# A change to a kernel

A Trainium2 kernel in Tile for eight cores. Each change is traced through the code before it is run; then its result is given, and at the end why.

## The inputs

From the reference program:

~~~python
D_MODEL = 1024
BATCH = 1
SEQ = 256
DEPTH = 2
GRID_W = 64
CTX_LEN = 256
D_FF = 2816
FFN_RES = 0.5
N_MOD = 9
RMS_EPS = 1e-6
NA_HEADS = 8
NA_HEAD_DIM = 64
NA_WIDTH = NA_HEADS * NA_HEAD_DIM
NA_KH = 8
NA_KW = 16
SC_WIDTH = D_MODEL // 2
AB_IN = 3 * NA_WIDTH + 3 * SC_WIDTH
AB_OUT = NA_WIDTH + SC_WIDTH
HY_WIDTH = D_MODEL
HY_EMB = 33
HY_BANDS = (HY_EMB - 1) // 2
HY_FFN = 64
HY_TARGET = 1e-2
HY_FAST_PCT = 0.3
HY_SLOW_PCT = 1.5
N_EVEN = (DEPTH + 1) // 2
N_ODD = DEPTH // 2
kernel_name = 'hybrid_na_shortconv_hyena_dit'
_drawn_inputs = setup_float32
def setup_float32(seed: int = 0) -> dict:
    key = jax.random.key(0)
    ks = jax.random.split(key, 26)
    f32 = jnp.float32
    nrm = lambda k, shape: jax.random.normal(k, shape, f32)
    lin = lambda k, shape, fan_in: nrm(k, shape) * fan_in ** -0.5
    return {
        'x': nrm(ks[0], (BATCH, SEQ, D_MODEL)),
        'c': nrm(ks[1], (BATCH, D_MODEL)),
        'ctx': nrm(ks[2], (BATCH, CTX_LEN, D_MODEL)),
        'c_ctx': nrm(ks[3], (D_MODEL,)),
        'w_mod': 0.5 * lin(ks[4], (DEPTH, D_MODEL, N_MOD * D_MODEL), D_MODEL),
        'b_mod': 0.02 * nrm(ks[5], (DEPTH, N_MOD * D_MODEL)),
        'norm_g': 1.0 + 0.05 * nrm(ks[6], (DEPTH, 6, D_MODEL)),
        'ffn_w_gate': lin(ks[7], (DEPTH, 2, D_MODEL, D_FF), D_MODEL),
        'ffn_w_up': lin(ks[8], (DEPTH, 2, D_MODEL, D_FF), D_MODEL),
        'ffn_w_down': lin(ks[9], (DEPTH, 2, D_FF, D_MODEL), D_FF),
        'ab_w_in': lin(ks[10], (N_EVEN, D_MODEL, AB_IN), D_MODEL),
        'na_rpb': 0.1 * nrm(ks[11], (N_EVEN, NA_HEADS, 2 * NA_KH - 1, 2 * NA_KW - 1)),
        'sc_conv_w': lin(ks[12], (N_EVEN, 3, SC_WIDTH), 3),
        'ab_w_out': lin(ks[13], (N_EVEN, AB_OUT, D_MODEL), AB_OUT),
        'hy_w_in': lin(ks[14], (N_ODD, D_MODEL, 3 * HY_WIDTH), D_MODEL),
        'hy_short_w': lin(ks[15], (N_ODD, 3, 3 * HY_WIDTH), 3),
        'hy_f_w1': lin(ks[16], (N_ODD, HY_EMB, HY_FFN), HY_EMB),
        'hy_f_b1': 0.02 * nrm(ks[17], (N_ODD, HY_FFN)),
        'hy_f_w2': lin(ks[18], (N_ODD, HY_FFN, HY_FFN), HY_FFN),
        'hy_f_b2': 0.02 * nrm(ks[19], (N_ODD, HY_FFN)),
        'hy_f_w3': lin(ks[20], (N_ODD, HY_FFN, HY_FFN), HY_FFN),
        'hy_f_b3': 0.02 * nrm(ks[21], (N_ODD, HY_FFN)),
        'hy_f_w4': lin(ks[22], (N_ODD, HY_FFN, 2 * HY_WIDTH), HY_FFN),
        'hy_sin_freq': 1.0 + 0.1 * nrm(ks[23], (N_ODD, HY_FFN)),
        'hy_bias': 0.5 * nrm(ks[24], (N_ODD, HY_WIDTH)),
        'hy_w_out': lin(ks[25], (N_ODD, HY_WIDTH, D_MODEL), HY_WIDTH),
    }
def setup_float32(seed=0):
    import zlib
    import numpy as np
    out = dict(_drawn_inputs(seed))
    spreads = {}
    factors = {'na_rpb': 31.813,
     'hy_f_b1': 5.879,
     'hy_f_b2': 5.167,
     'hy_f_b3': 6.319,
     'ctx': 8.0,
     'c_ctx': 5.461}
    for name, (base, spread) in spreads.items():
        noise = np.random.default_rng([zlib.crc32(name.encode()), seed]).standard_normal(out[name].shape)
        drawn = base * np.exp(spread * noise) if base else spread * noise
        out[name] = __import__('jax').numpy.asarray(drawn.astype(out[name].dtype))
    for name, factor in factors.items():
        out[name] = (out[name] * factor).astype(out[name].dtype)
    return out
def setup_inputs():
    return {k: jnp.asarray(v).astype(jnp.bfloat16) for k, v in setup_float32(0).items()}
~~~

## The kernel

This version passes the check below. Parts that the changes do not touch are left out, as marked.

~~~python
import math
import ml_dtypes
import numpy as np
import concourse.bass as bass
from concourse import mybir
BF = mybir.dt.bfloat16
F32 = mybir.dt.float32
ALU = mybir.AluOpType
AF = mybir.ActivationFunctionType
AX = mybir.AxisListType
GROUPS = [list(range(8))]
R8 = ("core_a", "core_b", "hbm")
D = 1024
EPS = 1e-6
CH = ((0, 128), (128, 128), (256, 96))
def input_shard_spec():
# ... lines 17 to 24 left out
        "sc_conv_w": (None, None, R8),
        "hy_bias": (None, R8),
        "hy_w_out": (None, R8, None),
    }
def _constants():
# ... lines 30 to 36 stand in the diff
    qc = 63 - p % 64
    start = np.clip(qc - 8, 0, 48)
    kc = np.arange(64)
# ... lines 40 to 50 left out
    bands = np.linspace(1e-4, 15, 16)[None, :]
    z = np.concatenate([t, np.cos(bands * w), -np.sin(bands * w)], axis=-1).astype(np.float32).T
    deltas = np.abs(np.linspace(math.log(1e-2) / 1.5, math.log(1e-2) / 0.3, 1024)).astype(np.float32).reshape(1, 1024)
# ... lines 54 to 65 stand in the diff
    with es:
        W = es.enter_context(tc.sbuf_pool(name="wts", bufs=1))
        P = es.enter_context(tc.sbuf_pool(name="work", bufs=2))
        PS = es.enter_context(tc.psum_pool(name="ps", bufs=2))
        def ps(tag, dt=F32):
            return PS.tile([128, 512] if dt == F32 else [128, 1024], dt, tag=tag, name="ps_" + tag)
        NOSYNC = mybir.DependencyInfo(mybir.DependencyClass.NoSync, mybir.DependencyReason.DATA)
        SYNC = mybir.DependencyInfo(mybir.DependencyClass.Sync, mybir.DependencyReason.DATA)
        big = []
        def after(inst, dep, info=NOSYNC):
            tc.add_manual_dep(inst.ins, dep.ins.name, info, reason="order")
        def dma(out, in_):
# ... lines 78 to 136 stand in the diff
                dma(out=own[(i * 2 + h) * 16 : (i * 2 + h) * 16 + 16, :], in_=ins[nm][0, bass.ds(pid * 16 + h * 128, 16), :])
        wab = W.tile([128, 8, 6, 64], BF, name="wab")
        for slot, piece in enumerate((0, 4, 1, 5, 2, 3)):
            bulk(out=wab[:, :, slot, :], in_=ins["ab_w_in"][0, :, bass.ds(pid * 64 + piece * 512, 64)].rearrange("(k p) n -> p k n", p=128))
        late = W.tile([128, 2304], BF, name="late")
        bulk(out=late[:], in_=c_late[:, :])
# ... lines 143 to 147 left out
        for qr in range(4):
            src = bass.AP(rpb.tensor if hasattr(rpb, "tensor") else rpb, (7 - qr) * 31 + 15 - 63, [[1, 64], [31, 4], [1, 64]])
            dma(out=raw[(qr % 2) * 64 : (qr % 2) * 64 + 64, qr // 2, :, :], in_=src)
        scw = W.tile([128, 3], BF, name="scw")
        dma(out=scw[64:128, :], in_=ins["sc_conv_w"][0].rearrange("k p -> p k"))
        wo = W.tile([128, 1024], BF, name="wo")
        bulk(out=wo[0:64, :], in_=ins["ab_w_out"][0, bass.ds(pid * 64, 64), :])
        bulk(out=wo[64:128, :], in_=ins["ab_w_out"][0, bass.ds(pid * 64 + 512, 64), :])
# ... lines 156 to 164 left out
        w4 = W.tile([64, 2, 128], BF, name="w4")
# ... lines 166 to 170 left out
        hyb = W.tile([1, 128], BF, name="hyb")
        dma(out=hyb[:], in_=ins["hy_bias"][:, :])
        delr = W.tile([128, 128], F32, name="delr")
        dma(out=delr[:], in_=c_del[0, bass.ds(pid * 128, 128)].partition_broadcast(128))
        negt = W.tile([128, 2], F32, name="negt")
        dma(out=negt[:], in_=c_negt[:, :])
        why = W.tile([128, 8, 3, 128], BF, name="why")
        for s in range(3):
            bulk(out=why[:, :, s, :], in_=ins["hy_w_in"][0, :, bass.ds(pid * 128 + s * 1024, 128)].rearrange("(k p) n -> p k n", p=128))
        who = W.tile([128, 1024], BF, name="who")
# ... lines 181 to 191 stand in the diff
            return v.unsqueeze(2).to_broadcast([128, v.shape[1], n])
        def exchange(kind, dst, src, pattern, stream):
            with tc.collective(replica_groups=GROUPS, shared_outs=[dst], sems=1, stream=stream) as cc:
                inc = cc.remote_dma_broadcast_einops(dst, src, remote_sem=cc.sems[0], **{kind: pattern})
                cc.wait_inc(cc.sems[0], inc, acquire=[dst])
# ... lines 197 to 201 left out
        class ModGroup:
            def __init__(self, l, parts, ncol, stream):
                self.l, self.parts, self.ncol, self.stream = l, parts, ncol, stream
                self.lo, self.hi = parts[0][0], parts[-1][1]
                self.nb = (self.hi - self.lo) * 8
            def mm(self):
                l, nb, ncol = self.l, self.nb, self.ncol
                pm = ps("m")
                pmv = pm[:, 0 : nb * 2].rearrange("p (j c) -> p j c", c=2)
                for p0, p1 in self.parts:
                    for j in range((p1 - p0) * 8):
                        T.matmul(pmv[:, (p0 - self.lo) * 8 + j, :], wm[l, p0][:, j * 128 : j * 128 + 128], sc[:], start=True, stop=True)
                part = P.tile([128, ncol, nb], F32, tag="part", name=f"part{l}{self.lo}")
                V.tensor_copy(out=part[:], in_=pmv[:, :, 0:ncol].rearrange("p j c -> p c j"))
                self.allp = P.tile([128, 8, ncol * nb], F32, tag="allp", name=f"allp{l}{self.lo}")
                exchange("repeat", self.allp[:], part[:].rearrange("p c j -> p (c j)"), "R p f -> S p R f", self.stream)
            def reduce(self):
                l, nb, ncol = self.l, self.nb, self.ncol
                tot = W.tile([128, ncol, nb], F32, name=f"tot{l}{self.lo}")
                V.tensor_reduce(out=tot[:].rearrange("p c j -> p (c j)"), in_=self.allp[:].rearrange("p r f -> p f r"), axis=AX.X, op=ALU.add)
                V.tensor_add(out=tot[:], in0=tot[:], in1=bmT[:, l, self.lo * 8 : self.hi * 8].unsqueeze(1).to_broadcast([128, ncol, nb]))
                for c in range(ncol):
                    for i in range(self.lo, self.hi):
                        mod[l, i, c] = tot[:, c, (i - self.lo) * 8 : (i - self.lo + 1) * 8]
        def vec_a(l, gi, i, c):
            t = W.tile([128, 8], F32, name=f"va{l}{i}{c}")
            V.scalar_tensor_tensor(out=t[:], in0=mod[l, i, c], scalar=1.0, in1=g_(l, gi), op0=ALU.add, op1=ALU.mult)
            return t
        def vec_w(l, gi, i, c, f):
# ... lines 231 to 296 stand in the diff
                self.sg = P.tile([128, 384], F32, name="sg")
                self.a = P.tile([128, 384], BF, name="act")
            def mm(self, dst, w, chunks):
                for c in chunks:
                    o, m = CH[c]
                    for kb in range(8):
                        T.matmul(dst[:m, c * 128 : c * 128 + 128], w[:, kb, o : o + m], self.hv(kb), start=(kb == 0), stop=(kb == 7))
            def U(self, chunks):
# ... lines 305 to 322 stand in the diff
            def D(self):
                w = wd[self.l, self.f]
                return down([(w[:m, c, :], self.a[:m, c * 128 : c * 128 + 128]) for c, (o, m) in enumerate(CH)], self.stream)
        class Chain:
            def __init__(self, recv, key, w, a, b, stream, last=False):
# ... lines 328 to 340 stand in the diff
                    T.matmul(pm[:, 0:16], ones, sq[:, b, :], start=(b == 0), stop=(b == 7))
                r = P.tile([128, 16], F32, name="rn")
                S.activation(out=r[:], in_=pm[:, 0:16], func=AF.Ln, bias=epst[:])
# ... lines 344 to 362 stand in the diff
            def S2(self):
                h = P.tile([128, 8, 16], BF, name="hsend")
                r2 = self.sums(self.sq2)
                V.tensor_mul(out=self.xa[:], in0=self.xa[:], in1=r2)
                V.tensor_add(out=h[:], in0=self.xa[:], in1=bc(self.b, 16))
                self.send(h)
            def send(self, h):
                self.hall = P.tile([128, 8, 8, 16], BF, tag="hall", name="hall", bufs=5)
                exchange("repeat", self.hall[:], h[:], "R p b t -> S p R b t", self.stream)
            def hv(self, kb):
# ... lines 373 to 406 stand in the diff
            junk = P.tile([128, 1024], BF, tag="k2", name="junk", bufs=4)
            src = xt[k // 2][:, k % 2, :]
            if eng == "act":
                S.activation(out=junk[:], in_=src, func=AF.Square, accum_out=ssq[:, k : k + 1])
# ... lines 411 to 530 stand in the diff
            pv = ps("m", BF)
            T.transpose(pv[:, 0:64], vt[:], ident[:64, :64])
            V.tensor_copy(out=vv[:, blk, :], in_=pv[:, 0:64])
        def inproj(h):
            hv = chx[h].hv
            p1, p2, p3 = ps("g"), ps("u"), ps("y")
# ... lines 537 to 540 left out
        def inproj_evac(h, p1, p2, p3):
            sl = slice(h * 128, h * 128 + 128)
            S.activation(out=gct[64:128, sl], in_=p1[64:128, 0:128], func=AF.Copy)
            S.activation(out=qT[:, sl], in_=p1[0:64, 0:128], func=AF.Copy, scale=0.125)
            V.tensor_copy(out=kT[:, sl], in_=p2[0:64, 0:128])
# ... lines 546 to 565 stand in the diff
        b3 = mod[0, 6, 0]
        w3 = vec_w(0, 5, 8, 0, 0.5)
        cat = W.tile([128, 256], BF, name="cat")
# ... lines 569 to 574 left out
        for h in range(2):
            p = ps("y")
            sl = slice(h * 128, h * 128 + 128)
# ... lines 578 to 591 left out
        for h in range(2):
            sc_ps = scp[h]
            sl = slice(h * 128, h * 128 + 128)
            T.matmul(sc_ps[:, 256:512], qT[:, sl], kT[:, 256:512], start=True, stop=True)
            nm = P.tile([128, 1], F32, name="nm")
            V.tensor_reduce(out=nm[:], in_=sc_ps[:], axis=AX.X, op=ALU.max, negate=True)
            pr = P.tile([128, 512], BF, name="pr")
# ... lines 599 to 601 left out
        recv = {}
        for h in range(2):
            pr, sm = prs[h]
            sl = slice(h * 128, h * 128 + 128)
# ... lines 606 to 617 stand in the diff
            V.tensor_copy(out=cat[0:64, sl], in_=po[0:64, 0:128])
            recv[h] = down([(wo[:], cat[:, sl])], ST[h])
# ... lines 620 to 626 stand in the diff
        def filt_mm(jb):
            pf = ps("m")
            T.matmul(pf[:, 0:256], hd[:, jb * 128 : jb * 128 + 128], w4f[:], start=True, stop=True)
            win = P.tile([128, 128], F32, name="win", bufs=1)
            S.activation(out=win[:], in_=delr[:], func=AF.Exp, scale=negt[:, jb : jb + 1])
# ... lines 632 to 641 stand in the diff
            pk = ps("m")
            pkv = pk[:].rearrange("p (q c) -> p q c", q=4)
            for q in range(4):
                src = fA if q < 2 else fB
                for jb in range(2):
# ... lines 647 to 654 stand in the diff
            psw = ps("m", BF)
# ... lines 656 to 670 stand in the diff
        f = [Ffn(ch[h].hv, 0, 1, ST[h]) for h in range(2)]
        r0 = run(f[0])
        m3.reduce()
        a4 = vec_a(1, 0, 1, 0)
        b4 = mod[1, 0, 0]
# ... lines 676 to 682 left out
        c0 = Chain(r0, (0, 0), w3[:], a4[:], b4, "A")
        r1 = run(f[1], c0)
        c1 = Chain(r1, (0, 1), w3[:], a4[:], b4, "B")
# ... lines 686 to 688 left out
        c0 = Chain(r0, (0, 0), w4v[:], a5[:], b5, "A")
        filt_mm(1)
        r1 = run(f[1], c0)
        c1 = Chain(r1, (0, 1), w4v[:], a5[:], b5, "B")
# ... lines 693 to 700 stand in the diff
                pi = ps(tag)
                for kb in range(8):
# ... lines 703 to 705 left out
        def hy_evac(h, ps3):
            for s, pi in enumerate(ps3):
                dst = pp[:, s, 1 + h * 128 : 129 + h * 128]
                if s == 1:
                    V.tensor_copy(out=dst, in_=pi[:, 0:128])
# ... lines 711 to 721 stand in the diff
        for s, tag in ((1, "u"), (2, "y"), (0, "g")):
            pc = ps(tag)
# ... lines 724 to 727 left out
        S.activation(out=x1s[:], in_=cv[1][:, 0:256], func=AF.Copy)
        uu = W.tile([128, 256], BF, name="uu")
        V.tensor_mul(out=uu[:], in0=cv[2][:, 0:256], in1=x1s[:])
        x0s = W.tile([128, 256], F32, name="x0s")
        S.activation(out=x0s[:], in_=cv[0][:, 0:256], func=AF.Copy)
        pt = ps("m", BF)
# ... lines 734 to 736 left out
        V.tensor_copy(out=uT[:], in_=pt[:, 0:256].rearrange("p (h c) -> p h c", h=2))
        pu = ps("g")
        puv = pu[:].rearrange("p (q c) -> p q c", q=4)
# ... lines 740 to 746 stand in the diff
        V.tensor_mul(out=PB[:], in0=puv, in1=KB[:])
        zz = W.tile([128, 256], BF, name="zz")
        recv = {}
        for h in range(2):
            sl = slice(h * 128, h * 128 + 128)
# ... lines 752 to 760 left out
        r0 = run(f[0])
        c0 = Chain(r0, (0, 0), w6[:], None, None, "A", last=True)
# ... lines 763 to 778 stand in the diff
        output(1, c1)
~~~

## The check

Each version is built for the chip and then run in the instruction-level simulator with its race detector on. The run must end, and the outputs must be finite and agree with the reference within bounds. A version can fail by a data race, a semaphore race, a deadlock, NaN or inf, wrong values, a read of memory that it has not written, or a refusal by the build. The simulator fills memory that was never written with NaN and refuses most reads of bytes that still belong to an earlier tile. Tile gives a tile its slot at its first write; tiles of one tag take their slots in the order in which the code first writes them, while other ready work may be reordered; a deadlock over slots is found when the kernel is built.

## Change 1, to the kernel above

~~~diff
--- before.py
+++ after.py
@@ -30,7 +30,7 @@
     p = np.arange(128)
     early = np.zeros((128, 256), np.float32)
     early[:, :128] = np.eye(128)
-    early[:, 128:] = 1.0 / D
+    early[:, 128:256] = 1.0 / D
     late = np.zeros((128, 128 + 128 + 2048), np.float32)
     qrev = (p // 64) * 64 + 63 - p % 64
     late[p, qrev] = 1.0
@@ -54,12 +54,13 @@
     negt = -t.astype(np.float32).reshape(2, 128).T.copy()
     bf = lambda a: np.ascontiguousarray(a).astype(ml_dtypes.bfloat16)
     f = lambda a: np.ascontiguousarray(a).astype(np.float32)
-    return bf(early), bf(late), f(z), f(deltas), f(negt)
+    early = np.concatenate([bf(early).view(np.float32), np.pad(f(z), ((0, 95), (0, 0)))], axis=1)
+    return early, bf(late), f(deltas), f(negt)
 def kernel(tc, ins, outs):
     nc = tc.nc
     out = outs[0]
     V, S, T = nc.vector, nc.scalar, nc.tensor
-    c_early, c_late, c_z, c_del, c_negt = [nc.inline_tensor(a, name=n) for n, a in zip(("k_early", "k_late", "k_z", "k_del", "k_negt"), _constants())]
+    c_early, c_late, c_del, c_negt = [nc.inline_tensor(a, name=n) for n, a in zip(("k_early", "k_late", "k_del", "k_negt"), _constants())]
     pid = nc.partition_id()
     from contextlib import ExitStack
     es = ExitStack()
@@ -78,59 +79,62 @@
             return nc.sync.dma_start(out=out, in_=in_)
         def bulk(out, in_):
             d = dma(out, in_)
-            if len(big) >= 2:
-                after(d, big[-2], SYNC)
+            depth = 3 if len(big) < 12 else 2
+            if len(big) >= depth:
+                after(d, big[-depth], SYNC)
             big.append(d)
-        sched = tc.manual_schedule(engines={mybir.EngineType.PE, mybir.EngineType.Activation, mybir.EngineType.DVE, mybir.EngineType.SP})
+        sched = tc.manual_schedule(engines={mybir.EngineType.PE, mybir.EngineType.Activation, mybir.EngineType.DVE, mybir.EngineType.SP, mybir.EngineType.Pool})
         es.enter_context(sched)
-        G_ = nc.gpsimd
+        pre_le = S.preload_act_table_set("natural_log_exp_and_others")
         cc_t = W.tile([128, 2], BF, name="cc_t")
         dma(out=cc_t[:, 0:1], in_=ins["c"].rearrange("o p -> p o"))
         wm = {}
-        def load_mod(l, p0, p1):
+        def load_mod(l, p0, p1, pieces=2):
             t = wm[l, p0] = P.tile([128, 3072], BF, name="wm", bufs=3)[:, 0 : (p1 - p0) * 1024]
-            n = (p1 - p0) * 512
-            for i in range(2):
+            n = (p1 - p0) * 1024 // pieces
+            for i in range(pieces):
                 bulk(out=t[:, i * n : (i + 1) * n], in_=ins["w_mod"][l, :, p0 * 1024 + i * n : p0 * 1024 + (i + 1) * n])
-        zt = W.tile([33, 256], F32, name="zt")
-        S.dma_start(out=zt[:], in_=c_z[:, :])
-        fw = {}
-        for nm, r in (("1", 33), ("2", 64), ("3", 64)):
-            fw[nm] = W.tile([r, 64], BF, name="fw" + nm)
-            S.dma_start(out=fw[nm][:], in_=ins["hy_f_w" + nm][0])
-        pre_silu = S.preload_act_table_set("silu_and_others")
-        load_mod(0, 0, 2)
+        load_mod(0, 0, 2, 1)
+        xt = [P.tile([128, 2, 1024], BF, tag="xt", name=n) for n in ("xt", "ct")]
+        bulk(out=xt[0][:, 0], in_=ins["x"][0, 0:128])
         dma(out=cc_t[:, 1:2], in_=ins["c_ctx"].rearrange("(p o) -> p o", o=1))
-        big.clear()
-        early = W.tile([128, 256], BF, name="early")
-        dma(out=early[:], in_=c_early[:, :])
+        early32 = W.tile([128, 384], F32, name="early")
+        dma(out=early32[:], in_=c_early[:, :])
+        early = early32[:, 0:128].bitcast(BF)
         ident, ones = early[:, 0:128], early[:, 128:256]
-        xt = [P.tile([128, 2, 1024], BF, tag="xt", name=n) for n in ("xt", "ct")]
-        for h in range(2):
-            bulk(out=xt[0][:, h], in_=ins["x"][0, h * 128 : h * 128 + 128])
         bmr = W.tile([72, 2, 128], BF, name="bmr")
         dma(out=bmr[:], in_=ins["b_mod"].rearrange("l (j p) -> j l p", p=128))
         ngr = W.tile([96, 128], BF, name="ngr")
         dma(out=ngr[:], in_=ins["norm_g"].rearrange("l i (b p) -> (l i b) p", p=128))
-        fb = W.tile([64, 4], BF, name="fb")
-        for i, nm in enumerate(("hy_f_b1", "hy_f_b2", "hy_f_b3", "hy_sin_freq")):
-            dma(out=fb[:, i : i + 1], in_=ins[nm].rearrange("o p -> p o"))
         wg, wu, wd = {}, {}, {}
+        def load_w(store, nm, key, l, f):
+            t = store[l, f] = W.tile([128, 8, 352], BF, name=f"{nm}{l}{f}")
+            src = ins[key][l, f].rearrange("(k p) n -> p k n", p=128)
+            for i in range(2):
+                bulk(out=t[:, 4 * i : 4 * i + 4], in_=src[:, 4 * i : 4 * i + 4])
         def load_gu(l, f):
-            for store, nm, key in ((wg, "wg", "ffn_w_gate"), (wu, "wu", "ffn_w_up")):
-                t = store[l, f] = W.tile([128, 8, 352], BF, name=f"{nm}{l}{f}")
-                src = ins[key][l, f].rearrange("(k p) n -> p k n", p=128)
-                for i in range(2):
-                    bulk(out=t[:, 4 * i : 4 * i + 4], in_=src[:, 4 * i : 4 * i + 4])
+            load_w(wg, "wg", "ffn_w_gate", l, f)
+            load_w(wu, "wu", "ffn_w_up", l, f)
         def load_d(l, f):
             t = wd[l, f] = W.tile([128, 3, 1024], BF, name=f"wd{l}{f}")
             bulk(out=t[:, 0:2, :], in_=ins["ffn_w_down"][l, f, 0:256].rearrange("(k p) n -> p k n", p=128))
             bulk(out=t[0:96, 2, :], in_=ins["ffn_w_down"][l, f, 256:352])
-        load_gu(0, 0)
-        load_mod(0, 2, 5)
+        load_w(wg, "wg", "ffn_w_gate", 0, 0)
+        bulk(out=xt[0][:, 1], in_=ins["x"][0, 128:256])
+        fw = {}
+        for nm, r in (("1", 33), ("2", 64), ("3", 64)):
+            fw[nm] = W.tile([r, 64], BF, name="fw" + nm)
+        dma(out=fw["1"][:], in_=ins["hy_f_w1"][0])
+        load_w(wu, "wu", "ffn_w_up", 0, 0)
+        fb = W.tile([64, 4], BF, name="fb")
+        for i, nm in enumerate(("hy_sin_freq", "hy_f_b1", "hy_f_b2", "hy_f_b3")):
+            dma(out=fb[:, (i + 3) % 4 : (i + 3) % 4 + 1], in_=ins[nm].rearrange("o p -> p o"))
+        for nm in ("2", "3"):
+            dma(out=fw[nm][:], in_=ins["hy_f_w" + nm][0])
         load_d(0, 0)
         for h in range(2):
             bulk(out=xt[1][:, h], in_=ins["ctx"][0, h * 128 : h * 128 + 128])
+        load_mod(0, 2, 5)
         own = P.tile([64, 1024], BF, name="own", bufs=1)
         for i, nm in enumerate(("x", "ctx")):
             for h in range(2):
@@ -181,11 +185,14 @@
         bulk(out=who[:], in_=ins["hy_w_out"][0])
         load_gu(1, 1)
         load_d(1, 1)
-        tables = {"silu": pre_silu}
         epst = W.tile([128, 1], F32, name="epst")
         V.memset(epst[:], EPS)
-        c43 = W.tile([128, 1], F32, name="c43")
-        V.memset(c43[:], 43.0)
+        warm = W.tile([128, 512], BF, name="warm")
+        V.memset(warm[:], 0.0)
+        def fill(n, cols=512):
+            p = ps("y")
+            for i in range(n):
+                T.matmul(p[:, 0:cols], warm[:, 0:128], warm[:, 0:cols], start=True, stop=True)
         I32 = mybir.dt.int32
         ST = ("A", "B")
         def bc(v, n):
@@ -231,66 +238,55 @@
             t = W.tile([128, 8], F32, name=f"vw{l}{i}{c}")
             V.scalar_tensor_tensor(out=t[:], in0=mod[l, i, c], scalar=f, in1=g_(l, gi), op0=ALU.mult, op1=ALU.mult)
             return t
-        def newton(sl, i):
-            v = W.tile([128, 2], F32, name=f"nv{i}")
-            it = W.tile([128, 2], I32, name=f"ni{i}")
-            yi = W.tile([128, 2], I32, name=f"ny{i}")
-            V.tensor_scalar(out=v[:], in0=ssq[:, sl], scalar1=1.0 / D, scalar2=EPS, op0=ALU.mult, op1=ALU.add)
-            V.tensor_single_scalar(out=it[:], in_=v[:].bitcast(I32), scalar=1, op=ALU.logical_shift_right)
-            V.tensor_scalar(out=yi[:], in0=it[:], scalar1=-1.0, scalar2=float(0x5F3759DF), op0=ALU.mult, op1=ALU.add)
-            y = yi[:].bitcast(F32)
-            for n in range(3):
-                t1 = W.tile([128, 2], F32, name=f"nt{i}{n}")
-                V.tensor_mul(out=t1[:], in0=y, in1=y)
-                V.scalar_tensor_tensor(out=t1[:], in0=t1[:], scalar=-0.5, in1=v[:], op0=ALU.mult, op1=ALU.mult)
-                dst = rr[:, sl] if n == 2 else W.tile([128, 2], F32, name=f"nz{i}{n}")[:]
-                V.scalar_tensor_tensor(out=dst, in0=t1[:], scalar=1.5, in1=y, op0=ALU.add, op1=ALU.mult)
-                y = dst
-        fbf = W.tile([64, 4], F32, name="fbf")
-        fbq = W.tile([64, 3], F32, name="fbq")
+        def rstd(k0, k1):
+            S.activation(out=rr[:, k0:k1], in_=ssq[:, k0:k1], func=AF.Ln, bias=epst[:], scale=1.0 / D)
+            S.activation(out=rr[:, k0:k1], in_=rr[:, k0:k1], func=AF.Exp, scale=-0.5)
+        MAGIC = 1.5 * 2.0**23
+        fbq = W.tile([64, 4], F32, name="fbq")
         fwf = {}
-        for nm, r in (("1", 33), ("2", 64), ("3", 64)):
-            fwf[nm] = W.tile([r, 64], F32, name="fwf" + nm)
-            G_.tensor_copy(out=fwf[nm][:], in_=fw[nm][:])
-        MAGIC = 1.5 * 2.0**23
-        filt = {"hd": zt}
+        filt = {}
+        def filter_prep():
+            for nm, r in (("1", 33), ("2", 64), ("3", 64)):
+                fwf[nm] = W.tile([r, 64], F32, name="fwf" + nm)
+                V.tensor_copy(out=fwf[nm][:], in_=fw[nm][:])
+            V.tensor_scalar(out=fbq[:, 3:4], in0=fb[:, 3:4], scalar1=1.0 / (2 * math.pi), scalar2=None, op0=ALU.mult)
+            V.tensor_scalar(out=fbq[:, 0:3], in0=fb[:, 0:3], scalar1=fbq[:, 3:4], scalar2=None, op0=ALU.mult)
         def filter_mm(i):
             nm = str(i + 1)
             filt["ph"] = ph = ps("m")
-            T.matmul(ph[0:64, 0:256], fwf[nm][:], filt["hd"][:], start=True, stop=True)
+            hd_ = early32[0:33, 128:384] if i == 0 else filt["hd"][:]
+            T.matmul(ph[0:64, 0:256], fwf[nm][:], hd_, start=True, stop=True)
         def filter_arg(i):
-            ar = W.tile([64, 256], F32, name="ar")
-            S.activation(out=ar[:], in_=filt["ph"][0:64, 0:256], func=AF.Identity, scale=fbf[:, 3:4], bias=fbq[:, i : i + 1])
-            kk = W.tile([64, 256], F32, name="kk")
-            G_.tensor_scalar(out=kk[:], in0=ar[:], scalar1=1.0 / (2 * math.pi), scalar2=MAGIC, op0=ALU.mult, op1=ALU.add)
-            G_.tensor_scalar(out=kk[:], in0=kk[:], scalar1=MAGIC, scalar2=-2 * math.pi, op0=ALU.subtract, op1=ALU.mult)
-            G_.tensor_add(out=ar[:], in0=ar[:], in1=kk[:])
-            G_.tensor_scalar(out=ar[:], in0=ar[:], scalar1=3.14159, scalar2=-3.14159, op0=ALU.min, op1=ALU.max)
+            ar = P.tile([64, 256], F32, name="ar", bufs=1)
+            V.tensor_scalar(out=ar[:], in0=filt["ph"][0:64, 0:256], scalar1=fbq[:, 3:4], scalar2=fbq[:, i : i + 1], op0=ALU.mult, op1=ALU.add)
+            kk = P.tile([64, 256], F32, name="kk", bufs=1)
+            V.tensor_scalar(out=kk[:], in0=ar[:], scalar1=MAGIC, scalar2=MAGIC, op0=ALU.add, op1=ALU.subtract)
+            V.tensor_sub(out=ar[:], in0=ar[:], in1=kk[:])
             filt["ar"] = ar
         def filter_sin(i):
             filt["hd"] = W.tile([64, 256], F32, name=f"hd{i}")
-            S.activation(out=filt["hd"][:], in_=filt["ar"][:], func=AF.Sin)
+            S.activation(out=filt["hd"][:], in_=filt["ar"][:], func=AF.Sin, scale=6.283185)
         PIECES = ((128, 0, 256), (96, 256, 384))
-        def evac(send, y, half):
-            src = y[:].rearrange("p (b s t) -> p b s t", b=4, s=8)
-            dst = send[:, :, half * 4 : half * 4 + 4, :].rearrange("p s b t -> p b s t")
-            S.activation(out=dst[:, 0:2], in_=src[:, 0:2], func=AF.Copy)
-            V.tensor_copy(out=dst[:, 2:4], in_=src[:, 2:4])
-        def down(pairs, stream, mid=None):
+        def down(pairs, stream):
             send = P.tile([128, 8, 8, 16], BF, name="send")
-            for half in range(2):
-                y = ps("y")
-                for b4 in range(4):
-                    b = half * 4 + b4
+            for tag, b0, b1, eng in (("y", 0, 4, "act"), ("y", 4, 6, "dve"), ("u", 6, 8, "act")):
+                y = ps(tag)
+                for b in range(b0, b1):
                     for i, (w, a) in enumerate(pairs):
-                        T.matmul(y[:, b4 * 128 : b4 * 128 + 128], w[:, b * 128 : b * 128 + 128], a, start=(i == 0), stop=(i == len(pairs) - 1))
-                evac(send, y, half)
+                        T.matmul(y[:, (b - b0) * 128 : (b - b0) * 128 + 128], w[:, b * 128 : b * 128 + 128], a, start=(i == 0), stop=(i == len(pairs) - 1))
+                src = y[:, 0 : (b1 - b0) * 128].rearrange("p (b s t) -> p b s t", b=b1 - b0, s=8)
+                dst = send[:, :, b0:b1, :].rearrange("p s b t -> p b s t")
+                if eng == "act":
+                    S.activation(out=dst, in_=src, func=AF.Copy)
+                else:
+                    V.tensor_copy(out=dst, in_=src)
             recv = P.tile([128, 8, 8, 16], BF, name="recv", bufs=3)
             exchange("rearrange", recv[:], send[:], "R p S b t -> S p R b t", stream)
             return recv
         class Ffn:
             def __init__(self, hv, l, f, stream, table=None):
                 self.hv, self.l, self.f, self.stream, self.table = hv, l, f, stream, table
+                self.t = {}
             def G(self):
                 self.g = ps("g")
                 self.mm(self.g, wg[self.l, self.f], (0, 1, 2))
@@ -305,18 +301,22 @@
                 if 0 in chunks:
                     self.u = ps("u")
                 self.mm(self.u, wu[self.l, self.f], chunks)
-            def silu(self, i):
+            def e(self, i):
                 m, lo, hi = PIECES[i]
                 gs = self.g[:m, lo:hi]
                 if self.table == "silu":
                     S.activation(out=self.sg[:m, lo:hi], in_=gs, func=AF.Silu)
                     return
-                t = P.tile([128, 256], F32, name="silt")[:m, 0 : hi - lo]
-                S.activation(out=t, in_=gs, func=AF.Relu, bias=c43[:m])
-                S.activation(out=t, in_=t, func=AF.Exp, bias=c43[:m], scale=-1.0)
+                t = self.t[i] = P.tile([128, 256], F32, name="silt")[:m, 0 : hi - lo]
+                S.activation(out=t, in_=gs, func=AF.Exp, scale=-1.0)
+                V.tensor_scalar_min(out=t, in0=t, scalar1=3.0e38)
+            def lx(self, i):
+                t = self.t[i]
                 S.activation(out=t, in_=t, func=AF.Ln, bias=1.0)
                 S.activation(out=t, in_=t, func=AF.Exp, scale=-1.0)
-                V.tensor_mul(out=self.sg[:m, lo:hi], in0=gs, in1=t)
+            def sgm(self, i):
+                m, lo, hi = PIECES[i]
+                V.tensor_mul(out=self.sg[:m, lo:hi], in0=self.g[:m, lo:hi], in1=self.t[i])
             def act(self, i):
                 m, lo, hi = PIECES[i]
                 V.tensor_mul(out=self.a[:m, lo:hi], in0=self.u[:m, lo:hi], in1=self.sg[:m, lo:hi])
@@ -328,13 +328,14 @@
                 self.recv, self.key, self.w, self.a, self.b, self.stream, self.last = recv, key, w, a, b, stream, last
             def R(self):
                 yp = ps("m")
-                yv = yp[:, 0:128].rearrange("p (b t) -> p b t", b=8)
+                yv = self.yv = yp[:, 0:128].rearrange("p (b t) -> p b t", b=8)
                 for s in range(8):
                     T.matmul(yv, ident, self.recv[:, s], start=(s == 0), stop=(s == 7))
+            def R2(self):
                 self.sq = P.tile([128, 8, 16], BF, name="sq")
-                S.activation(out=self.sq[:], in_=yv, func=AF.Square)
+                S.activation(out=self.sq[:], in_=self.yv, func=AF.Square)
                 self.yw = P.tile([128, 8, 16], F32, name="yw")
-                V.tensor_mul(out=self.yw[:], in0=yv, in1=bc(self.w, 16))
+                V.tensor_mul(out=self.yw[:], in0=self.yv, in1=bc(self.w, 16))
             def sums(self, sq):
                 pm = ps("m")
                 for b in range(8):
@@ -344,19 +345,21 @@
                 S.activation(out=r[:], in_=r[:], func=AF.Exp, scale=-0.5)
                 return r[:].unsqueeze(1).to_broadcast([128, 8, 16])
             def S1(self):
-                r = self.sums(self.sq)
-                V.tensor_mul(out=self.yw[:], in0=self.yw[:], in1=r)
+                self.r1 = self.sums(self.sq)
+            def M(self):
+                V.tensor_mul(out=self.yw[:], in0=self.yw[:], in1=self.r1)
                 xn = P.tile([128, 8, 16], F32, name="xnew", bufs=4)
+                if self.last:
+                    h = P.tile([128, 8, 16], BF, name="hsend")
+                    V.tensor_add(out=h[:], in0=self.yw[:], in1=res[self.key])
+                    self.send(h)
+                    return
                 V.tensor_add(out=xn[:], in0=self.yw[:], in1=res[self.key])
                 res[self.key] = xn[:]
-                if self.last:
-                    h = P.tile([128, 8, 16], BF, name="hsend")
-                    V.tensor_copy(out=h[:], in_=xn[:])
-                    self.send(h)
-                    return
+                self.xn = xn
+            def A(self):
                 self.xa = P.tile([128, 8, 16], F32, name="xa")
-                V.tensor_mul(out=self.xa[:], in0=xn[:], in1=bc(self.a, 16))
-                self.xn = xn
+                V.tensor_mul(out=self.xa[:], in0=self.xn[:], in1=bc(self.a, 16))
             def Q(self):
                 self.sq2 = P.tile([128, 8, 16], BF, name="sq2")
                 S.activation(out=self.sq2[:], in_=self.xn[:], func=AF.Square)
@@ -373,34 +376,48 @@
                 return self.hall[:, :, kb, :]
         def run(F, C=None):
             F.G()
+            F.e(0)
+            F.lx(0)
             if C:
                 C.R()
-            F.silu(0)
+                C.R2()
+            F.sgm(0)
+            F.e(1)
             F.U((0,))
             if C:
                 C.S1()
+                C.M()
+            F.lx(1)
             F.U((1, 2))
-            F.silu(1)
+            F.act(0)
             if C and not C.last:
                 C.Q()
-            F.act(0)
+            F.sgm(1)
             F.act(1)
             if C and not C.last:
+                C.A()
                 C.S2()
             return F.D()
         def chain_all(C):
             C.R()
+            C.R2()
             C.S1()
+            C.M()
             if not C.last:
                 C.Q()
+                C.A()
                 C.S2()
+        fill(7)
         sc = W.tile([128, 2], BF, name="sc")
-        S.activation(out=sc[:], in_=cc_t[:], func=AF.Silu)
-        filter_mm(0)
+        ct_ = W.tile([128, 2], F32, name="ct_")
+        S.activation(out=ct_[:], in_=cc_t[:], func=AF.Exp, scale=-1.0)
+        V.tensor_scalar_min(out=ct_[:], in0=ct_[:], scalar1=3.0e38)
+        S.activation(out=ct_[:], in_=ct_[:], func=AF.Ln, bias=1.0)
+        S.activation(out=ct_[:], in_=ct_[:], func=AF.Exp, scale=-1.0)
+        V.tensor_mul(out=sc[:], in0=ct_[:], in1=cc_t[:])
         m0 = ModGroup(0, [(0, 2)], 2, "A")
         m0.mm()
-        G_.tensor_copy(out=fbf[:], in_=fb[:])
-        G_.tensor_mul(out=fbq[:], in0=fbf[:, 0:3], in1=fbf[:, 3:4].to_broadcast([64, 3]))
+        fill(4)
         ssq = W.tile([128, 4], F32, name="ssq")
         rr = W.tile([128, 4], F32, name="rr")
         def stat(k, eng):
@@ -411,120 +428,139 @@
             else:
                 V.scalar_tensor_tensor(out=junk[:], in0=src, scalar=1.0, in1=src, op0=ALU.mult, op1=ALU.mult, accum_out=ssq[:, k : k + 1])
         stat(0, "act")
-        stat(1, "dve")
-        filter_arg(0)
+        rstd(0, 1)
         pt = ps("m", BF)
         for l in range(2):
             T.transpose(pt[:, l * 72 : l * 72 + 72], bmr[:, l, :], ident[:72, :72])
         T.transpose(pt[:, 144:240], ngr[:], ident[:96, :96])
-        newton(slice(0, 2), 0)
         xns = {}
-        def scale_x(k, eng):
+        def scale_x(k):
             xn = xns[k] = P.tile([128, 1024], BF, tag="k2", name="xn", bufs=4)
-            eng.tensor_scalar(out=xn[:], in0=xt[k // 2][:, k % 2, :], scalar1=rr[:, k : k + 1], scalar2=None, op0=ALU.mult)
+            V.tensor_scalar(out=xn[:], in0=xt[k // 2][:, k % 2, :], scalar1=rr[:, k : k + 1], scalar2=None, op0=ALU.mult)
         xT = {}
-        def transposes(k):
-            xT[k] = ps("g" if k % 2 == 0 else "u", BF)
-            for b in range(8):
-                T.transpose(xT[k][:, b * 128 : b * 128 + 128], xns[k][:, b * 128 : b * 128 + 128], ident)
+        XB = ((0, 5), (5, 8))
+        def transposes(k, tags):
+            xT[k] = [ps(t, BF) for t in tags]
+            for p, (lo, hi) in zip(xT[k], XB):
+                for b in range(lo, hi):
+                    T.transpose(p[:, (b - lo) * 128 : (b - lo) * 128 + 128], xns[k][:, b * 128 : b * 128 + 128], ident)
         h0 = {}
-        def modulate(k, nact):
+        def modulate(k):
             ht = h0[k] = P.tile([128, 8, 128], BF, tag="hall", name=f"h0{k}", bufs=5)
             c = k // 2
-            for b in range(8):
-                src, sv, bv = xT[k][:, b * 128 : b * 128 + 128], a1[c][:, b : b + 1], b1[c][:, b : b + 1]
-                if b % 8 >= 8 - nact:
-                    S.activation(out=ht[:, b, :], in_=src, func=AF.Identity, scale=sv, bias=bv)
-                else:
-                    V.tensor_scalar(out=ht[:, b, :], in0=src, scalar1=sv, scalar2=bv, op0=ALU.mult, op1=ALU.add)
-        scale_x(0, V)
-        scale_x(1, V)
-        transposes(0)
-        transposes(1)
+            for i, (lo, hi) in enumerate(XB):
+                for b in range(lo, hi):
+                    src, sv, bv = xT[k][i][:, (b - lo) * 128 : (b - lo) * 128 + 128], a1[c][:, b : b + 1], b1[c][:, b : b + 1]
+                    if i == 1:
+                        S.activation(out=ht[:, b, :], in_=src, func=AF.Identity, scale=sv, bias=bv)
+                    else:
+                        V.tensor_scalar(out=ht[:, b, :], in0=src, scalar1=sv, scalar2=bv, op0=ALU.mult, op1=ALU.add)
+        def h0v(k):
+            return lambda kb: h0[k][:, kb, :]
+        scale_x(0)
+        transposes(0, "mu")
         V.tensor_copy(out=bmT[:], in_=pt[:, 0:144].rearrange("p (l j) -> p l j", l=2))
         V.tensor_copy(out=ngT[:], in_=pt[:, 144:240])
+        fill(2)
         m0.reduce()
         a1 = [vec_a(0, 0, 1, c) for c in range(2)]
         b1 = [mod[0, 0, c] for c in range(2)]
-        modulate(0, 3)
-        modulate(1, 3)
-        filter_sin(0)
-        def h0v(k):
-            return lambda kb: h0[k][:, kb, :]
+        modulate(0)
+        stat(1, "act")
+        rstd(1, 2)
+        S.preload_act_table_set("silu_and_others")
+        scale_x(1)
         fx = [Ffn(h0v(k), 0, 0, ST[k % 2], "silu" if k < 2 else None) for k in range(4)]
         res = {}
-        F = fx[0]
+        recv = {}
+        fx[0].G()
+        transposes(1, "mu")
+        fx[0].e(0)
+        fx[0].e(1)
+        modulate(1)
+        fx[0].U((0, 1, 2))
+        fx[0].act(0)
+        fx[0].act(1)
+        filter_prep()
+        filter_mm(0)
+        filter_arg(0)
+        filter_sin(0)
+        fx[1].G()
+        fx[1].e(0)
+        fx[1].e(1)
+        filter_mm(1)
+        filter_arg(1)
+        filter_sin(1)
+        recv[0] = fx[0].D()
+        filter_mm(2)
+        filter_arg(2)
+        filter_sin(2)
+        hd = filt["hd"]
+        S.preload_act_table_set("natural_log_exp_and_others")
+        fx[1].U((0, 1, 2))
+        fx[1].act(0)
+        fx[1].act(1)
+        stat(2, "dve")
+        recv[1] = fx[1].D()
+        rstd(2, 3)
+        scale_x(2)
+        transposes(2, "mu")
+        modulate(2)
+        stat(3, "act")
+        rstd(3, 4)
+        pt = ps("m", BF)
+        for b in range(8):
+            T.transpose(pt[:, b * 64 : b * 64 + 64], own[:, b * 128 : b * 128 + 128], ident[:64, :64])
+        rest = W.tile([128, 4, 8, 16], F32, name="rest")
+        V.tensor_copy(out=rest[:], in_=pt[:, 0:512].rearrange("p (b k q) -> p k b q", b=8, k=4))
+        for i in range(2):
+            for h in range(2):
+                res[i, h] = rest[:, i * 2 + h]
+        scale_x(3)
+        F = fx[2]
         F.G()
-        F.silu(0)
+        F.e(0)
+        F.lx(0)
+        F.sgm(0)
+        F.e(1)
+        m1 = ModGroup(0, [(2, 5)], 2, "B")
+        m1.mm()
         F.U((0, 1, 2))
-        F.silu(1)
+        F.lx(1)
+        F.sgm(1)
         F.act(0)
         F.act(1)
-        filter_mm(1)
-        m1 = ModGroup(0, [(2, 5)], 2, "B")
-        m1.mm()
-        filter_arg(1)
-        recv = {}
-        recv[0] = F.D()
-        filter_sin(1)
-        F = fx[1]
-        F.G()
-        F.silu(0)
-        F.silu(1)
-        filter_mm(2)
-        filter_arg(2)
-        F.U((0, 1, 2))
+        transposes(3, "mg")
+        modulate(3)
+        recv[2] = F.D()
         m1.reduce()
         w1 = [vec_w(0, 1, 2, c, 0.5) for c in range(2)]
         a2 = [vec_a(0, 2, 4, c) for c in range(2)]
         b2 = [mod[0, 3, c] for c in range(2)]
-        F.act(0)
-        F.act(1)
-        filter_sin(2)
-        hd = filt["hd"]
-        tables["le"] = S.preload_act_table_set("natural_log_exp_and_others")
-        stat(2, "dve")
-        stat(3, "act")
-        pt = ps("m", BF)
-        for b in range(8):
-            T.transpose(pt[:, b * 64 : b * 64 + 64], own[:, b * 128 : b * 128 + 128], ident[:64, :64])
-        rest = W.tile([128, 4, 8, 16], F32, name="rest")
-        recv[1] = F.D()
-        V.tensor_copy(out=rest[:], in_=pt[:, 0:512].rearrange("p (b k q) -> p k b q", b=8, k=4))
-        for i in range(2):
-            for h in range(2):
-                res[i, h] = rest[:, i * 2 + h]
-        newton(slice(2, 4), 1)
-        scale_x(2, G_)
-        scale_x(3, V)
-        transposes(2)
-        modulate(2, 3)
         chx = [Chain(recv[h], (0, h), w1[0][:], a2[0][:], b2[0], ST[h]) for h in range(2)]
-        recv[2] = run(fx[2], chx[0])
-        transposes(3)
-        modulate(3, 3)
-        recv[3] = run(fx[3], chx[1])
-        chc = [Chain(recv[2 + h], (1, h), w1[1][:], a2[1][:], b2[1], ST[h]) for h in range(2)]
+        chc = [Chain(recv[2], (1, 0), w1[1][:], a2[1][:], b2[1], "A")]
+        recv[3] = run(fx[3], chx[0])
+        chc.append(Chain(recv[3], (1, 1), w1[1][:], a2[1][:], b2[1], "B"))
         qT = W.tile([64, 256], BF, name="qT")
         kT = W.tile([64, 512], BF, name="kT")
         vv = W.tile([128, 4, 64], BF, name="vv")
         gb = W.tile([128, 256], BF, name="gb")
         gx = W.tile([128, 258], BF, name="gx")
         gct = W.tile([128, 256], F32, name="gct")
-        G_.memset(gx[64:128, 0:1], 0.0)
-        G_.memset(gx[64:128, 257:258], 0.0)
+        V.memset(gx[64:128, 0:1], 0.0)
+        V.memset(gx[64:128, 257:258], 0.0)
         bm = W.tile([128, 2, 4, 64], BF, name="bm")
         m01b = m01.unsqueeze(1).to_broadcast([128, 8, 64])
         mnegb = mneg.unsqueeze(1).to_broadcast([128, 8, 64])
         rawv = raw[:].rearrange("p h r c -> p (h r) c")
         bmv = bm[:].rearrange("p h r c -> p (h r) c")
-        G_.tensor_mul(out=bmv, in0=rawv, in1=m01b)
-        G_.tensor_add(out=bmv, in0=bmv, in1=mnegb)
+        V.tensor_mul(out=bmv, in0=rawv, in1=m01b)
+        V.tensor_add(out=bmv, in0=bmv, in1=mnegb)
         dg = W.tile([128, 3, 64], BF, name="dg")
         scf = W.tile([128, 3], F32, name="scf")
-        G_.tensor_copy(out=scf[64:128, :], in_=scw[64:128, :])
+        V.tensor_copy(out=scf[64:128, :], in_=scw[64:128, :])
         for k in range(3):
-            G_.tensor_scalar(out=dg[64:128, k, :], in0=early[64:128, 64:128], scalar1=scf[64:128, k : k + 1], scalar2=None, op0=ALU.mult)
+            V.tensor_scalar(out=dg[64:128, k, :], in0=early[64:128, 64:128], scalar1=scf[64:128, k : k + 1], scalar2=None, op0=ALU.mult)
         def v_finish(src, blk):
             vt = P.tile([64, 128], BF, name="vt")
             V.tensor_copy(out=vt[:], in_=src)
@@ -546,20 +582,35 @@
             V.tensor_mul(out=gx[64:128, 1 + h * 128 : 129 + h * 128], in0=p2[64:128, 0:128], in1=gct[64:128, sl])
             S.activation(out=gb[64:128, sl], in_=p3[64:128, 0:128], func=AF.Copy)
             v_finish(p3[0:64, 0:128], h)
+        m2 = ModGroup(0, [(5, 7), (7, 9)], 1, "A")
+        C, C2 = chx[1], chc[0]
+        C.R()
+        C.R2()
+        C2.R()
+        C2.R2()
+        C.S1()
+        C.M()
+        C2.S1()
+        C2.M()
+        C.Q()
+        C2.Q()
+        C.A()
+        C.S2()
+        C2.A()
+        C2.S2()
         pA = inproj(0)
-        chc[0].R()
         inproj_evac(0, *pA)
-        m2 = ModGroup(0, [(5, 7), (7, 9)], 1, "A")
-        chc[0].S1()
-        chc[0].Q()
-        chc[0].S2()
         m2.mm()
+        C = chc[1]
+        C.R()
+        C.R2()
+        C.S1()
+        C.M()
+        C.Q()
+        C.A()
+        C.S2()
         pB = inproj(1)
         inproj_evac(1, *pB)
-        chc[1].R()
-        chc[1].S1()
-        chc[1].Q()
-        chc[1].S2()
         m2.reduce()
         w2 = vec_w(0, 3, 5, 0, 1.0)
         a3 = vec_a(0, 4, 7, 0)
@@ -606,12 +657,15 @@
             V.reciprocal(out=sm[:], in_=sm[:])
             di = P.tile([128, 128], BF, name="di")
             V.tensor_scalar(out=di[:], in0=ident, scalar1=sm[:], scalar2=None, op0=ALU.mult)
-            pT = ps("g")
-            for kb in range(4):
-                T.matmul(pT[:, kb * 128 : kb * 128 + 128], pr[:, kb * 128 : kb * 128 + 128], di[:], start=True, stop=True)
             pTs = P.tile([128, 512], BF, name="pTs")
-            S.activation(out=pTs[:, 0:256], in_=pT[:, 0:256], func=AF.Copy)
-            V.tensor_copy(out=pTs[:, 256:512], in_=pT[:, 256:512])
+            for i, tag in enumerate(("g", "u")):
+                pT = ps(tag)
+                for kb in range(2):
+                    T.matmul(pT[:, kb * 128 : kb * 128 + 128], pr[:, (2 * i + kb) * 128 : (2 * i + kb) * 128 + 128], di[:], start=True, stop=True)
+                if i == 0:
+                    S.activation(out=pTs[:, 0:256], in_=pT[:, 0:256], func=AF.Copy)
+                else:
+                    V.tensor_copy(out=pTs[:, 256:512], in_=pT[:, 0:256])
             po = ps("m")
             for kb in range(4):
                 T.matmul(po[0:64, 0:128], vv[:, kb, :], pTs[:, kb * 128 : kb * 128 + 128], start=(kb == 0), stop=(kb == 3))
@@ -620,7 +674,7 @@
         m3 = ModGroup(1, [(0, 3), (3, 6), (6, 9)], 1, "A")
         ch = [Chain(recv[h], (0, h), w2[:], a3[:], b3, ST[h]) for h in range(2)]
         w4f = W.tile([64, 256], F32, name="w4f")
-        G_.tensor_copy(out=w4f[:], in_=w4[:].rearrange("p d c -> p (d c)"))
+        V.tensor_copy(out=w4f[:], in_=w4[:].rearrange("p d c -> p (d c)"))
         fA = W.tile([128, 2, 128], BF, name="fA")
         fB = W.tile([128, 2, 128], BF, name="fB")
         ffs = {}
@@ -632,10 +686,10 @@
             ff = P.tile([128, 2, 128], F32, name="ff", bufs=1)
             V.tensor_mul(out=ff[:], in0=pf[:, 0:256].rearrange("p (d c) -> p d c", d=2), in1=win[:].unsqueeze(1).to_broadcast([128, 2, 128]))
             if jb == 0:
-                G_.memset(ff[0:1, 1, :], 0.0)
-                G_.tensor_add(out=ff[0:1, 0, :], in0=ff[0:1, 0, :], in1=hyb[:])
-            G_.tensor_add(out=fA[:, jb, :], in0=ff[:, 0, :], in1=ff[:, 1, :])
-            G_.tensor_sub(out=fB[:, jb, :], in0=ff[:, 0, :], in1=ff[:, 1, :])
+                V.memset(ff[0:1, 1, :], 0.0)
+                V.tensor_add(out=ff[0:1, 0, :], in0=ff[0:1, 0, :], in1=hyb[:])
+            V.tensor_add(out=fA[:, jb, :], in0=ff[:, 0, :], in1=ff[:, 1, :])
+            V.tensor_sub(out=fB[:, jb, :], in0=ff[:, 0, :], in1=ff[:, 1, :])
         KA = W.tile([128, 4, 128], F32, name="KA")
         KB = W.tile([128, 4, 128], F32, name="KB")
         def filt_dft():
@@ -647,8 +701,8 @@
                     T.matmul(pkv[:, q, :], fwdc[:, jb, q * 128 : q * 128 + 128], src[:, jb, :], start=(jb == 0), stop=(jb == 1))
             S.activation(out=KA[:, 0:2, :], in_=pkv[:, 0:2, :], func=AF.Copy, scale=1.0 / 256)
             S.activation(out=KB[:, 0:2, :], in_=pkv[:, 2:4, :], func=AF.Copy, scale=1.0 / 256)
-            G_.tensor_copy(out=KA[:, 2:4, :], in_=KA[:, 0:2, :])
-            G_.tensor_scalar(out=KB[:, 2:4, :], in0=KB[:, 0:2, :], scalar1=-1.0, scalar2=None, op0=ALU.mult)
+            V.tensor_copy(out=KA[:, 2:4, :], in_=KA[:, 0:2, :])
+            V.tensor_scalar(out=KB[:, 2:4, :], in0=KB[:, 0:2, :], scalar1=-1.0, scalar2=None, op0=ALU.mult)
         hsw = W.tile([128, 9], F32, name="hsw")
         hdg = W.tile([128, 9, 128], BF, name="hdg")
         def hy_short():
@@ -656,15 +710,21 @@
             T.transpose(psw[:, 0:9], hsr[:], ident[:9, :9])
             V.tensor_copy(out=hsw[:], in_=psw[:, 0:9])
             for k in range(9):
-                G_.tensor_scalar(out=hdg[:, k, :], in0=ident, scalar1=hsw[:, k : k + 1], scalar2=None, op0=ALU.mult)
-        def second_pair(c0, c1, fill=None):
+                V.tensor_scalar(out=hdg[:, k, :], in0=ident, scalar1=hsw[:, k : k + 1], scalar2=None, op0=ALU.mult)
+        def second_pair(c0, c1):
             c0.R()
+            c0.R2()
             c0.S1()
+            c0.M()
             c0.Q()
+            c0.A()
             c1.R()
+            c1.R2()
             c0.S2()
             c1.S1()
+            c1.M()
             c1.Q()
+            c1.A()
             c1.S2()
         second_pair(*ch)
         m3.mm()
@@ -693,8 +753,8 @@
         hy_short()
         filt_dft()
         pp = W.tile([128, 3, 258], BF, name="pp")
-        G_.memset(pp[:, :, 0:1], 0.0)
-        G_.memset(pp[:, :, 257:258], 0.0)
+        V.memset(pp[:, :, 0:1], 0.0)
+        V.memset(pp[:, :, 257:258], 0.0)
         def hy_in(h, c):
             out = []
             for s, tag in enumerate(("g", "u", "y")):
@@ -711,11 +771,14 @@
                 else:
                     S.activation(out=dst, in_=pi[:, 0:128], func=AF.Copy)
         c1.R()
+        c1.R2()
+        c1.S1()
+        c1.M()
+        c1.Q()
+        c1.A()
         p0 = hy_in(0, c0)
-        c1.S1()
+        c1.S2()
         hy_evac(0, p0)
-        c1.Q()
-        c1.S2()
         p1 = hy_in(1, c1)
         hy_evac(1, p1)
         cv = {}
@@ -740,7 +803,6 @@
         for q in range(4):
             for h in range(2):
                 T.matmul(puv[:, q, :], fwdc[:, h, q * 128 : q * 128 + 128], uT[:, h, :], start=(h == 0), stop=(h == 1))
-        us = P.tile([128, 4, 128], BF, name="us", bufs=1)
         PA = W.tile([128, 4, 128], BF, name="PA")
         PB = W.tile([128, 4, 128], BF, name="PB")
         V.tensor_mul(out=PA[:], in0=puv, in1=KA[:])
@@ -763,16 +825,19 @@
         r1 = run(f[1], c0)
         c1 = Chain(r1, (0, 1), w6[:], None, None, "B", last=True)
         def output(h, c):
-            pt = ps("g" if h == 0 else "u", BF)
             hc = P.tile([128, 8, 128], BF, tag="k2", name="hc", bufs=4)
             hcv = hc[:].rearrange("p b (r t) -> p r b t", r=8)
             V.tensor_copy(out=hcv[:, :, 0:4, :], in_=c.hall[:, :, 0:4, :])
             S.activation(out=hcv[:, :, 4:8, :], in_=c.hall[:, :, 4:8, :], func=AF.Copy)
-            for b in range(8):
-                T.transpose(pt[:, b * 128 : b * 128 + 128], hc[:, b, :], ident)
             ot = P.tile([128, 1024], BF, tag="k2", name="ot", bufs=4)
-            S.activation(out=ot[:, 0:512], in_=pt[:, 0:512], func=AF.Copy)
-            V.tensor_copy(out=ot[:, 512:1024], in_=pt[:, 512:1024])
+            for i, tag in enumerate("gu"):
+                pt = ps(tag, BF)
+                for b in range(4):
+                    T.transpose(pt[:, b * 128 : b * 128 + 128], hc[:, i * 4 + b, :], ident)
+                if i == 0:
+                    S.activation(out=ot[:, 0:512], in_=pt[:, 0:512], func=AF.Copy)
+                else:
+                    V.tensor_copy(out=ot[:, 512:1024], in_=pt[:, 0:512])
             dma(out=out[0, h * 128 : h * 128 + 128, :], in_=ot[:])
         output(0, c0)
         chain_all(c1)
~~~

### Trace

1. The diff, in order.
- Constants: `early` becomes a float32 array of 128 viewed columns plus padded `z`; `k_z` disappears.
- Loads: `bulk` depth 3 then 2; `big.clear()` and the ScalarE DMAs go; load order changes; Pool joins the manual schedule.
- New `warm` and `fill` (tag "y"); `c43`, `tables`, `newton`, `fbf`, `zt`, `us` go; `rstd` arrives.
- Filter: argument in turns, on VectorE, tags `ar`, `kk` with one slot.
- `down`: three PSUM tiles, tags "y", "y", "u".
- `Ffn.silu` splits into `e`, `lx`, `sgm`; `Chain` into `R`, `R2`, `S1`, `M`, `A`, `Q`, `S2`.
- Opening sequence reordered; transposes on "mu" and "mg"; attention, output and hyena work regrouped; Pool compute moves to VectorE.

2. Do the packed constants keep their shapes? 256 bf16 columns viewed as float32 give 128; `np.pad(f(z), ((0, 95), (0, 0)))` turns 33 rows into 128, so the array is 128 by 384, which `early32` matches. `early32[:, 0:128].bitcast(BF)` is 256 columns, so `ident` and `ones` are as before. `early32[0:33, 128:384]` is the 33 by 256 `z`, float32 like `fwf["1"]`. Bytes and dtypes agree.

3. Does each loaded operand have a writer? `(i + 3) % 4` sends `hy_sin_freq` to column 3 and the biases to 0, 1, 2, as `fbq` reads them. `fw["1"]`, `"2"`, `"3"` are all loaded. With `pieces=1`, `n = 2048` covers the whole (0, 2) tile. `xt[0]` halves are loaded separately before `stat(0)` and `stat(1)`. In `bulk`, the third call has `len(big)` 2 and no wait; the fourth waits on `big[-3]`; from length 12 on, `big[-2]`. Every target is an earlier DMA, so no cycle comes from it.

4. Is the filter argument equal? `fbq[:, 3:4]` is freq/2π and columns 0 to 2 are bias times that, so `ar` is the phase in turns. Adding and subtracting 1.5·2^23 rounds in fp32, the subtraction leaves at most 0.5, and `scale=6.283185` gives at most 3.1415925, below π. Both pointer scalars are float32. `filter_arg(1)` needs the one `ar` slot, released by `filter_sin(0)`, which stands earlier in the code.

5. PSUM slots, two per tag: can a first write precede a reader of the tile two back? Tag "m": m0 (1), `pt` (2), `transposes(0)` (3, after the `part` copy), `transposes(1)` (4, after the `bmT`/`ngT` copies), `ph` (5, after `modulate(0)`), `ph` (6, after `modulate(1)`), `ph` (7), `transposes(2)` (8), `own` (9, after `filter_arg(2)`), m1 (10, after `modulate(2)`), `transposes(3)` (11, after the `rest` copy), `chx[0].R` (12, after m1's copy). Tag "u": transposes 1 and 2, `fx[0].U` 3, `fx[0].D` 4 after `modulate(1)`, `fx[1].U` 5, `fx[1].D` 6, `transposes(2)` 7, `fx[2].U` 8, `D` 9. Tag "g": `fx[0]`, `fx[1]`, `fx[2]`, `transposes(3)`, `fx[3]`. Each earlier reader is already issued in the code. `fill` tiles have no reader and release after their matmuls.

6. SBUF tags. "k2", four slots: junk, xn, junk, xn, junk, xn, junk, xn; the sixth needs xn 0, read by `transposes(0)`; the eighth needs xn 1, read by `transposes(1)`. "recv", three slots: `recv[3]` needs `recv[0]`, read by `chx[0].R` inside `run(fx[3], chx[0])` before `F.D()`. "hall", five slots: h00 to h03, `chx[0]`, then `chx[1]` needs h00, done after `fx[0].U`. "silt", two slots: both `t[0]` and `t[1]` end at `sgm` before the next Ffn's `e`. "rn" in `second_pair`: `c1.S1` takes the first, which `c0.M` has read.

7. "xnew" deserves a second look: the add in `M` reads `res[self.key]` and writes `xn`. After chx 0, chx 1, chc 0 and chc 1, the fifth tile is written while the first is still read by that add. Would it wait for itself? The slots of `chc[0]` and `chc[1]` have ended with `A` and `Q`, and slots come from a free pool, so one is open. The first-write order of the five equals the older order, and `last` chains now take none.

8. Activation tables. The first preload serves `Exp`, `Ln` and `Square`; silu comes before `fx[0].e(0)`, the three sines follow under it as they did before, and the ln/exp set returns before `rstd(2, 3)`. ScalarE is in the manual schedule, so the code's order holds. `epst` is memset before `rstd(0, 1)`.

9. New sigmoid: exp(-g), clamp, ln(1+t), exp(-t) equals 1/(1+exp(-g)). For `sc`, `c_ctx` near 22 in magnitude gives about 4e9, finite. Normalised g stays far from 88, so no inf arises. `sgm` and `act` each take one PSUM input, which the Trainium skill's PSUM page allows VectorE.

10. `down`: the "y" tiles take b 0–3 and 4–5, "u" takes 6–7; `send` is covered exactly, 4+2+2. Accumulation groups sharing a bank run one after another, so a later `start=True` clears only bits of finished groups. In attention, `(2 * i + kb) * 128` covers 0 to 511 and fills both halves of `pTs`. In `output`, `hc[:, i * 4 + b]` covers eight blocks into `ot`.

11. `last` chains: `M` sends `yw + res` in bf16 directly; `run` and `chain_all` skip `Q`, `A`, `S2`. `chx[1]` and `chc[0]` interleave with separate tiles, and `chc[1]` comes after `recv[3]`. Both `chx` halls precede the `inproj` that reads them.

12. VectorE now waits for `raw`, `late` and `scw` before `chx[1].R2`, hence before `m2.mm`. Could a weight load ahead of them on SP wait for m2? Only the sixth `wm` tile would; the other `load_mod` calls are left out. Leftover uses of `G_` or `tables` are equally unseen. Space changes by about a KiB or two: `warm` and `early` grow, `zt` and `us` go.

13. Nothing printed fails. The riskiest new access is the shared "m"/"u" rotation across transposes, filter and chains; `modulate(0)` and `modulate(1)` ahead of the later writers close it. The forecast is that the version should pass, with residual doubt over the unseen load order.

Verdict before the run: it passes the check (chance of passing: 83 in 100).

### Result

The version passed the check.

## Why change 1 passed

A near version produced NaN or inf:

~~~text
concourse.bass_interp.WorkerFailure: Worker process crashed during simulation: 1 (exit code 1), 2 (exit code 1), 3 (exit code 1), 4 (exit code 1), 6 (exit code 1), 7 (exit code 1), 8 (exit code 1)
Worker 1 raised bass_rust.NonfiniteError: k_early has 228 nan elements, 0.23193359375%
(The other workers' errors are in this exception's `raised`, and on stderr.)
~~~

From that version to this one:

~~~diff
--- before.py
+++ after.py
@@ -29,5 +29,5 @@
 def _constants():
     p = np.arange(128)
-    early = np.zeros((128, 768), np.float32)
+    early = np.zeros((128, 256), np.float32)
     early[:, :128] = np.eye(128)
     early[:, 128:256] = 1.0 / D
@@ -55,6 +55,5 @@
     bf = lambda a: np.ascontiguousarray(a).astype(ml_dtypes.bfloat16)
     f = lambda a: np.ascontiguousarray(a).astype(np.float32)
-    early = bf(early)
-    early[:33, 256:768] = np.ascontiguousarray(z).view(ml_dtypes.bfloat16)
+    early = np.concatenate([bf(early).view(np.float32), np.pad(f(z), ((0, 95), (0, 0)))], axis=1)
     return early, bf(late), f(deltas), f(negt)
 def kernel(tc, ins, outs):
@@ -100,6 +99,7 @@
         bulk(out=xt[0][:, 0], in_=ins["x"][0, 0:128])
         dma(out=cc_t[:, 1:2], in_=ins["c_ctx"].rearrange("(p o) -> p o", o=1))
-        early = W.tile([128, 768], BF, name="early")
-        dma(out=early[:], in_=c_early[:, :])
+        early32 = W.tile([128, 384], F32, name="early")
+        dma(out=early32[:], in_=c_early[:, :])
+        early = early32[:, 0:128].bitcast(BF)
         ident, ones = early[:, 0:128], early[:, 128:256]
         bmr = W.tile([72, 2, 128], BF, name="bmr")
@@ -255,5 +255,5 @@
             nm = str(i + 1)
             filt["ph"] = ph = ps("m")
-            hd_ = early[0:33, 256:768].bitcast(F32) if i == 0 else filt["hd"][:]
+            hd_ = early32[0:33, 128:384] if i == 0 else filt["hd"][:]
             T.matmul(ph[0:64, 0:256], fwf[nm][:], hd_, start=True, stop=True)
         def filter_arg(i):
~~~

The easiest place to break was the packing of the float32 filter grid `z` into the constant that also holds `ident` and `ones`. The near version wrote `early[:33, 256:768] = np.ascontiguousarray(z).view(ml_dtypes.bfloat16)`, so the whole constant, `k_early`, was typed bf16. Half of those bf16 elements are the low 16 bits of float32 numbers, arbitrary bits, and some have an all-ones exponent with a nonzero mantissa.

The message counts them: "k_early has 228 nan elements, 0.23193359375%". 228 of 128 × 768 = 98304 elements is that percentage, so the check read the constant as bf16, the dtype of the view `c_early[:, :]` through which `dma(out=early[:], in_=c_early[:, :])` reads it without a bitcast, and stopped the run; that `early[0:33, 256:768].bitcast(F32)` would have read the right floats in the later matmul did not help that DMA.

The line that holds is `early = np.concatenate([bf(early).view(np.float32), np.pad(f(z), ((0, 95), (0, 0)))], axis=1)`. Under float32 the `z` part is finite numbers. The bf16 pairs are finite too: the upper half supplies the exponent, and 1.0, 0 and 1/1024 never give all ones. `early32[:, 0:128].bitcast(BF)` restores 256 bf16 columns, and `early32[0:33, 128:384]` feeds the first filter matmul.

On a chip. No chip run of this version is shown, and a pass in the simulator leaves that open.

The trace in hindsight. The forecast was right. Step 2 decided it: it recounted 128 + 256 = 384 columns and the bitcast, but asked only about shapes and dtypes, not whether each view is finite, which is what the near version broke.

Step 5's counts hold: for tags "m", "u" and "g" the reader of the tile two back stands earlier in the code at each first write it lists. Step 12's "about a KiB or two" is too high: per partition `warm` and the growth of `early` add 1,024 bytes each and `zt` gives 1,024 back, so the net is about 1 KiB, or about nothing if the unused `us` had held its 1,024; `c43`, `fbf` and the tiles of `newton` go as well. Its "Only the sixth `wm` tile" is also false if the loads follow the order of use: `m2` reads two `wm` tiles, the third and the fourth, so with three slots the seventh waits for `m2` too.

Step 12 rested on left-out lines: other `load_mod` calls, uses of `G_` or `tables`. The pass settles those doubts for the build and the simulator.

To carry over. When constants of two dtypes are packed into one tensor, check that every element is finite under the dtype of each view through which an instruction or a DMA reads it, the loading DMA included, not only under the bitcast of a later read; float32 bits read as bf16 can be NaN, while these bf16 pairs read as float32 are not.
